# A change to a kernel

A Trainium2 kernel in raw Bass. Each change is traced through the code before it is run; then its result is given, and at the end why.

## The inputs

From the reference program:

~~~python
D_MODEL = 1024
BATCH = 1
SEQ = 512
DEPTH = 1
DEC_BATCH = 8
DEC_SEQ = 1
PAST_LEN = 2048
PAGE_SIZE = 128
MLA_HEADS = 8
D_NOPE = 128
D_ROPE = 64
D_QK = D_NOPE + D_ROPE
D_V = 128
D_LATENT = 512
ROPE_THETA = 10000.0
Q_BLOCK = 128
D_INNER = 2 * D_MODEL
SSM_HEADDIM = 64
SSM_HEADS = D_INNER // SSM_HEADDIM
SSM_GROUPS = 4
D_STATE = 128
CONV_W = 4
CONV_DIM = D_INNER + 2 * SSM_GROUPS * D_STATE
SSD_CHUNK = 128
PEER_HEADS = 8
N_KEYS = 128
N_EXPERTS = N_KEYS * N_KEYS
D_KEY = 256
PEER_TOPK = 16
TOK_BLOCK = 128
N_ADA = 6
EPS = 1e-6
IN_SPLITS = (MLA_HEADS * D_QK, D_LATENT, D_ROPE, D_INNER, CONV_DIM, SSM_HEADS, D_MODEL, D_MODEL)
IN_DIM = sum(IN_SPLITS)
IN_OFFSETS = tuple(int(v) for v in np.cumsum(IN_SPLITS)[:-1])
kernel_name = "hybrid_mla_ssd_peer_adaln_step"
~~~

The reference program's inputs, by name, type and shape:

~~~text
x_prompt: float32 [1, 512, 1024]
x_sample: float32 [8, 1, 1024]
c_prompt: float32 [1, 1024]
c_sample: float32 [8, 1024]
cache_ckv: float32 [1, 160, 128, 512]
cache_kpe: float32 [1, 160, 128, 64]
page_table: int32 [8, 16]
state_conv: float32 [1, 8, 3, 3072]
state_ssm: float32 [1, 8, 32, 64, 128]
w_ada: float32 [1, 1024, 6144]
b_ada: float32 [1, 6144]
g_mix: float32 [1, 1024]
w_in: float32 [1, 1024, 9312]
g_q: float32 [1, 192]
g_ckv: float32 [1, 512]
w_uk: float32 [1, 512, 8, 128]
w_uv: float32 [1, 512, 8, 128]
g_k: float32 [1, 192]
conv_w: float32 [1, 4, 3072]
conv_b: float32 [1, 3072]
dt_bias: float32 [1, 32]
a_log: float32 [1, 32]
d_skip: float32 [1, 32]
g_ssm: float32 [1, 2048]
w_br_a: float32 [1, 1024, 1024]
w_br_b: float32 [1, 2048, 1024]
w_out: float32 [1, 1024, 1024]
g_ffn: float32 [1, 1024]
peer_wq: float32 [1, 1024, 2048]
peer_keys1: float32 [1, 8, 128, 128]
peer_keys2: float32 [1, 8, 128, 128]
peer_u: float32 [1, 16384, 1024]
peer_v: float32 [1, 16384, 1024]
~~~

## The kernel

This version passes the check below. Parts that the changes do not touch are left out, as marked.

~~~python
from contextlib import ExitStack, contextmanager
import numpy as np
import concourse.bass as bass
from concourse import mybir
F32 = mybir.dt.float32
I32 = mybir.dt.int32
F32R = mybir.dt.float32r
U32 = mybir.dt.uint32
ALU = mybir.AluOpType
ACT = mybir.ActivationFunctionType
X = mybir.AxisListType.X
P = 128
D = 1024
KD = D // P
TP = 512
TS = 8
T = TP + TS
TT = TP // P
H = 8
NOPE, ROPE, DV, LAT = 128, 64, 128, 512
DQK = NOPE + ROPE
KL = LAT // P
PAST, PAGE = 2048, 128
NT = PAST // PAGE
DI, HD, SH, G, N = 2048, 64, 32, 4, 128
# ... lines 26 to 29 left out
PH, NK, DK, TK = 8, 128, 256, 16
SL = PH * TK
IN = H * DQK + LAT + ROPE + DI + CD + SH + 2 * D
EPS = 1e-6
HALF = T // 2
# ... lines 35 to 46 left out
    def sb(self, name, shape, dt=F32):
        return self.ctx.enter_context(self.nc.sbuf_tensor(f"{self.tag}_{name}", shape, dt))
# ... lines 49 to 54 left out
    before = nc.snapshot_sems()
# ... lines 56 to 79 left out
    def __init__(self, nc, m, A, K, columns, banks, group, more=()):
        self.A, self.K, self.columns, self.banks, self.group = A, K, columns, banks, group
# ... lines 82 to 84 left out
        self.quarters, self.bias = m.sb("quarters", [P, 2, group]), m.sb("bias", [TS + 1, 2, group])
# ... lines 86 to 88 left out
        at, n, b = self.columns[j], len(self.w), j % 2
# ... lines 90 to 118 left out
def conditioned(nc, A, K, S, h_hi, h_lo, ahead, W, ps, psP, spare, held):
    with ExitStack() as ctx:
# ... lines 121 to 126 left out
        squares, gain = (m.sb("squares", [P, D]), W.w[:, 1].rearrange("p k n -> p (k n)")), m.sb("gain", [P, KD])
        ss, ms, rms, rstd = (m.sb(n, [P, TT + 1]) for n in ("ss", "ms", "rms", "rstd"))
        mul, add, root_table = m.sb("mul", [P, KD, TS + 1]), m.sb("add", [P, KD, TS + 1]), m.sb("root_table", [P, 1])
# ... lines 130 to 173 left out
        def _(pe):
# ... lines 175 to 220 left out
            for k in range(KD):
# ... lines 222 to 225 left out
                for s in range(2):
                    cols = slice(s * HALF, (s + 1) * HALF)
# ... lines 228 to 345 left out
class ProjectionWeights:
# ... lines 347 to 351 left out
    def load(self, sp, first, end):
        for c in range(first, min(end, len(self.chunks))):
            if c >= 2:
                sp.wait_ge(self.lowered, c - 1)
            of = self.chunks[c]
# ... lines 357 to 373 left out
    def product(self, pe, out, c, h_hi, h_lo):
        pe.wait_ge(self.lowered, c + 1)
        for k in range(KD):
            for s in range(2):
                cols = slice(s * HALF, (s + 1) * HALF)
# ... lines 379 to 421 left out
        at = slice(half * KL // 2, (half + 1) * KL // 2)
# ... lines 423 to 428 left out
        for at in (0, ROPE):
# ... lines 430 to 453 left out
def attention(nc, A, K, L, I, proj, oT, spare, outs, yT, g_ssm, y_sq):
    with ExitStack() as ctx:
# ... lines 456 to 688 left out
        def _(act):
# ... lines 690 to 692 left out
            def squares(t):
# ... lines 694 to 700 left out
            def root(t):
                n = rows(t)
                act.wait_ge(k_meaned, t + 1)
                act.activation(root_k[0:n, :], ss[0:n, :], ACT.Sqrt, scale=1.0 / DQK, bias=K["eps"][0:n, :]).then_inc(k_rooted, 1)
# ... lines 705 to 714 left out
            def exponential(h, q):
                w = (q + 1) * P
                act.wait_ge(shifted, TT * h + AT[q] + 1)
                act.activation(probs[:, h % 2, PACK[q]:PACK[q] + w], bank[q][:, 0:w], ACT.Exp, bias=shift[:, q:q + 1], scale=rqs[:, q * H + h:q * H + h + 1],
                               accum_out=total[:, q:q + 1]).then_inc(exped, 1)
# ... lines 720 to 759 left out
            act.activation(root_q[:, :].rearrange("p (t i e) -> p t i e", t=TT, e=2), bank[6][:, :].rearrange("p (t i r) -> p t i r", t=TT, i=4)[:, :, :, 0:2], ACT.Sqrt,
                           scale=1.0 / DQK, bias=K["eps"][:, :]).then_inc(q_rooted, 1)
# ... lines 762 to 782 left out
        def _(dve):
            then = Chain(dve, chain)
            wide = lambda ap, k: ap.unsqueeze(2).to_broadcast([ap.shape[0], ap.shape[1], k])
# ... lines 786 to 797 left out
            def scale(t):
# ... lines 799 to 816 left out
                    then(dve.tensor_tensor(bank[q][:, w - P:w], bank[q][:, w - P:w], K["bias"][:, :], ALU.add))
# ... lines 818 to 905 left out
def convolution(nc, A, K, S, W, FIRST, h_hi, h_lo, proj, outs, psP, ps):
    with ExitStack() as ctx:
# ... lines 908 to 957 left out
        def _(act):
# ... lines 959 to 961 left out
            for c in range(KC + 1):
                if c < KC:
# ... lines 964 to 971 left out
                    act.activation(y[:, s, 0:TP], raw[:, s, 0:TP], ACT.Identity, scale=params[:, c, NR:NR + 1],
                                   bias=params[:, c, b0:b0 + 1])
                    act.activation(y[:, s, TP:], params[:, c, 0:NR:CW - 1], ACT.Identity, scale=params[:, c, NR:NR + 1],
                                   bias=params[:, c, b0:b0 + 1]).then_inc(began, 1)
# ... lines 976 to 978 left out
                if c and c % 4 == 0:
                    g = c // 4 - 1
                    cols = slice(g * 512, (g + 1) * 512)
# ... lines 982 to 1019 left out
def prompt_scan(nc, A, K, S, W, FIRST, h_hi, h_lo, proj, acs_dram, outs, shared, I, ps):
# ... lines 1021 to 1023 left out
    with ExitStack() as ctx:
# ... lines 1025 to 1034 left out
        to_end, end = m.sb("to_end", [P, SH]), m.sb("end", [P, SH])
# ... lines 1036 to 1059 left out
        TOKENS, CB, Y, GROWTH, USES = 0, 5, 6, 10, 14
# ... lines 1061 to 1163 left out
        def _(act):
# ... lines 1165 to 1171 left out
            def squares(first, end):
# ... lines 1173 to 1209 left out
        def _(dve):
# ... lines 1211 to 1221 left out
            for c in range(TT):
# ... lines 1223 to 1272 left out
                for g in range(G):
                    dve.wait_ge(grown, 4 * c + g + 1)
                    part, new = state[:, g * 512:(g + 1) * 512], bank_of(c, GROWTH + g)[:, :]
# ... lines 1276 to 1287 left out
def sample_scan(nc, A, K, S, W, FIRST, h_hi, h_lo, proj, acs_dram, outs, I, ps):
    ORDER = 9
    with ExitStack() as ctx:
# ... lines 1291 to 1297 left out
        bias, a_log = m.sb("bias", [SH, 1]), m.sb("a_log", [SH, 1])
# ... lines 1299 to 1307 left out
        wide = m.sb("wide", [P, 2 * G, P])
# ... lines 1309 to 1402 left out
        def _(dve):
# ... lines 1404 to 1410 left out
            dve.tensor_scalar(x[:, :], S["dt_raw"][:, :], bias[:, :], None, ALU.add).then_inc(biased, 1)
# ... lines 1412 to 1441 left out
            for b in range(TS):
                at = {seq: c for c, seq in sequence_at.items()}[b]
                dve.tensor_copy(wide[:, :, :], S["x"][:, XB:XB + 2 * G, TP + b:TP + b + 1].to_broadcast([P, 2 * G, P])).then_inc(widened, 1)
# ... lines 1445 to 1468 left out
def merge(nc, A, K, proj, x, x_lo, mT, parts, ada_dram):
    with ExitStack() as ctx:
# ... lines 1471 to 1474 left out
        wide = lambda name: A[name].rearrange("l (k p) n -> p (l k) n", p=P)
        W = ProjectionWeights(nc, m, [wide(name)[:, k:k + KD, d * P:(d + 1) * P] for d in range(KD) for name, k in (("w_br_a", 0), ("w_br_b", 0), ("w_br_b", KD))])
        gate, part = m.sb("gate", [P, 2, 2, T]), m.sb("part", [P, 2, TP])
# ... lines 1478 to 1554 left out
        def _(dve):
# ... lines 1556 to 1567 left out
            for d in range(KD):
# ... lines 1569 to 1580 left out
                dve.tensor_tensor(part[:, b, :], psA[:, b, :], gate[:, b, 0, 0:TP], ALU.mult).then_inc(parted, 1)
# ... lines 1582 to 1585 left out
                dve.tensor_tensor(mT[:, d, :], part[:, b, :], gate_b[:, 0:TP], ALU.add).then_inc(used, 1)
            add_row(ROWS - 1)
GS = 4
UR, VR, NPG = 6, 7, 24
LAG, BEHIND = 7, 6
PAGE_LAG = 5
# ... lines 1592 to 1596 left out
NSLOT, EXTRA = TT * SL, TK // 2
# ... lines 1598 to 1600 left out
def after(eng, sem, n):
    if n > 0:
        eng.wait_ge(sem, n)
def search_buffers(m):
    return {"s2": m.sb("s2", [P, 2, NK]), "v": m.sb("v16", [P, 2, TK]), "at": m.sb("at", [P, 2, TK], U32),
            "cand": m.sb("cand", [P, TK, TK]), "cand2": m.sb("cand2", [P, TK, TK]),
            "best": m.sb("best", [P, TK]), "j": m.sb("j", [P, TK], U32), "part": m.sb("part", [P, 2, TK], U32), "hot": m.sb("hot", [P, 2, TK, TK]), "picked": m.sb("picked", [P, 2, TK]),
            "low": m.sb("low", [P, UNITS + 1]), "total": m.sb("total", [P, UNITS + 1]),
            "count_i": m.sb("count_i", [P, TK], I32), "count": m.sb("count", [P, TK])}
def search_part(dve, find, found, exped, chosen, i, p, s, ids):
    s2, v, at, cand, cand2, best, j, part, hot, picked, count = (find[k] for k in (
        "s2", "v", "at", "cand", "cand2", "best", "j", "part", "hot", "picked", "count"))
    flat = lambda tile: tile[:, :, :].rearrange("p a b -> p (a b)")
    wide = [P, 2, TK, TK]
    after(dve, found, FOUND * i + p)
    if p == 0:
        after(dve, chosen, i)
        dve.max(v[:, 0, 0:8], s[:, 0, :])
        dve.max(v[:, 1, 0:8], s[:, 1, :]).then_inc(found, 1)
    elif p == 1:
        for side in range(2):
            dve.max_index(at[:, side, 0:8], v[:, side, 0:8], s[:, side, :])
            last = dve.match_replace(s2[:, side, :], v[:, side, 0:8], s[:, side, :], BIG)
        last.then_inc(found, 1)
    elif p == 2:
        dve.max(v[:, 0, 8:16], s2[:, 0, :])
        dve.max(v[:, 1, 8:16], s2[:, 1, :]).then_inc(found, 1)
    elif p == 3:
        dve.max_index(at[:, 0, 8:16], v[:, 0, 8:16], s2[:, 0, :])
        dve.max_index(at[:, 1, 8:16], v[:, 1, 8:16], s2[:, 1, :]).then_inc(found, 1)
    elif p == 4:
        dve.tensor_tensor(cand[:, :, :], v[:, 0, :].unsqueeze(2).to_broadcast([P, TK, TK]),
                          v[:, 1, :].unsqueeze(1).to_broadcast([P, TK, TK]), ALU.add).then_inc(found, 1)
    elif p == 5:
        after(dve, exped, i)
        dve.max(best[:, 0:8], flat(cand)).then_inc(found, 1)
    elif p == 6:
        dve.max_index(j[:, 0:8], best[:, 0:8], flat(cand))
        dve.match_replace(flat(cand2), best[:, 0:8], flat(cand), BIG).then_inc(found, 1)
    elif p == 7:
        dve.max(best[:, 8:16], flat(cand2)).then_inc(found, 1)
    elif p == 8:
        dve.max_index(j[:, 8:16], best[:, 8:16], flat(cand2)).then_inc(found, 1)
    elif p == 9:
        dve.tensor_scalar(part[:, 0, :], j[:, :], 4, None, ALU.logical_shift_right)
        dve.tensor_scalar(part[:, 1, :], j[:, :], TK - 1, None, ALU.bitwise_and).then_inc(found, 1)
    elif p == 10:
        dve.tensor_tensor(hot[:, :, :, :], part[:, :, :].unsqueeze(3).to_broadcast(wide),
                          count[:, :].unsqueeze(1).unsqueeze(1).to_broadcast(wide), ALU.is_equal).then_inc(found, 1)
    elif p == 11:
        dve.tensor_tensor(hot[:, :, :, :], hot[:, :, :, :], at[:, :, :].unsqueeze(2).to_broadcast(wide), ALU.mult).then_inc(found, 1)
    elif p == 12:
        dve.tensor_reduce(picked[:, :, :], hot[:, :, :, :], X, ALU.add).then_inc(found, 1)
    else:
        dve.scalar_tensor_tensor(ids, picked[:, 0, :], float(NK), picked[:, 1, :], ALU.mult, ALU.add).then_inc(chosen, 1)
def experts(nc, A, K, L, parts, shared, D_, outs):
    with ExitStack() as ctx:
        m = Mem(nc, ctx, "mix")
        h2, gate2 = m.sb("h2", [P, 2, D]), m.sb("gate2", [P, D])
        ids, gate = m.sb("ids", [P, TT, SL], I32), m.sb("gate", [P, TT, SL])
        dots, coef = m.sb("dots", [P, 2, SL]), m.sb("coef", [P, 2, SL])
# ... lines 1662 to 1667 stand in the diff
        part_sum, share, o_raw = m.sb("part_sum", [P, H]), m.sb("share", [P, H]), m.sb("o_raw", [P, LAT])
        newpad, sel, kpe_sq = m.sb("newpad", [P, TS, H]), m.sb("sel", [P, H]), m.sb("kpe_sq", [P, ROPE])
        warm = m.sb("warm", [P, 64])
        table = m.sb("table", [1, PAGES], I32)
        q_pair = m.sb("q_pair", [2 * ROPE, TS, 2, H])
        mine, mineT = m.sb("mine", [P, TS]), m.sb("mineT", [TS, P // TS, TS])
        oT_s, mT_s, h2T_s = m.sb("oT_s", [P, H, WIDE]), m.sb("mT_s", [P, KD, WIDE]), m.sb("h2T_s", [P, KD, WIDE])
        ss_s, ms_s, rms_s, rstd_s = (m.sb(n, [TS, 1]) for n in ("ss_s", "ms_s", "rms_s", "rstd_s"))
        s_s = m.sb("s_s", [P, 2, NK])
        ids_s, gate_s = m.sb("ids_s", [P, TK], I32), m.sb("gate_s", [P, TK])
# ... lines 1678 to 1680 left out
        v, u = m.sb("v", [P, VR, D]), m.sb("u", [P, UR, D])
        xt, mul2, add2 = [flat2(sc[:, 8 + 4 * b:12 + 4 * b]) for b in range(2)], flat2(sc[:, 16:20]), flat2(sc[:, 20:24])
        gate1, gain2 = flat2(sc[:, 24:28]), flat2(sc[:, 28:32])
        squares, w_hi = gain2, v[:, VR - 4:VR, :]
        mT = shared[:, :].rearrange("p (k t) -> p k t", k=KD)
        with ExitStack() as early:
# ... lines 1687 to 1689 left out
            w_lo = e.sb("w_lo", [P, KD // 2, D])
# ... lines 1691 to 1706 left out
        add_s = h2[0:TS, 0, :]
# ... lines 1708 to 1716 left out
        keys_s = shared[:, 0:2048].rearrange("p (s h n) -> p s h n", s=2, h=PH)
        keysT_s = shared[:, 2048:4096].rearrange("p (j n) -> p j n", j=2 * PH)
        pair = [m.ps(f"pair{b}", [P, 2, 512]) for b in range(4)]
        bank = [pair[b // 2][:, b % 2, :] for b in range(8)]
        psT, psK, psN, psO = bank[0], bank[1], (bank[2], bank[3], bank[4]), bank[5]
# ... lines 1722 to 1728 stand in the diff
        normed, h2_turned, h2_copied, h2_stored = S("normed"), S("h2_turned"), S("h2_copied"), S("h2_stored")
        wq_in, keys_in = [S(f"wq_in{b}") for b in range(2)], [S(f"keys_in{b}") for b in range(2)]
        keys_turned, keys_copied, q_summed, q_copied, scored, s_copied = (S(n) for n in (
            "keys_turned", "keys_copied", "q_summed", "q_copied", "scored", "s_copied"))
        counted, zeroed, found, lowest, exped, inverted, chosen = (S(n) for n in ("counted", "zeroed", "found", "lowest", "exped", "inverted", "chosen"))
        u_in, u_used = [S(f"u_in{k}") for k in range(UR)], [S(f"u_used{k}") for k in range(UR)]
# ... lines 1735 to 1753 left out
        wide = lambda name: A[name].rearrange("l (k p) n -> p (l k) n", p=P)
# ... lines 1755 to 1768 left out
        FIRST = 3
# ... lines 1770 to 1780 left out
        end = [page_slot[(q + 1) * NT - 1] + PAGE_LAG for q in range(TS)]
# ... lines 1782 to 1804 left out
        def _(sp):
            x_rows = A["x_prompt"].rearrange("b (t p) d -> t p (b d)", p=P)
            for c in range(2):
                if c:
                    sp.dma_start(xt[0], x_rows[0]).then_inc(x_in[0], 16)
                    sp.dma_start(gate1, ada_row(2)).then_inc(gate1p_in, 16)
                for j, part in enumerate((w_lo, w_hi)):
                    sp.dma_start(part[:, :, c * 512:(c + 1) * 512], wide("w_out")[:, 4 * j:4 * j + 4, c * 512:(c + 1) * 512]).then_inc(wo_in[2 * c + j], 16)
            sp.dma_start(gain2, A["g_ffn"].to_broadcast([P, D])).then_inc(gain_in, 16)
            sp.dma_start(mul2, ada_row(4)).then_inc(gain_in, 16)
            sp.dma_start(add2, ada_row(3)).then_inc(add_in, 16)
            def query_weights(n):
# ... lines 1817 to 1824 left out
                sp.dma_start(wq[:, n % 2], wide("peer_wq")[:, :, h * WQ:(h + 1) * WQ]).then_inc(wq_in[n % 2], 16)
            def rows_out(t):
                sp.wait_ge(x1_made, t + 1)
                sp.dma_start(D_["x1"][t], xt[t % 2]).then_inc(x1_stored[t % 2], 16)
                sp.wait_ge(normed, t + 1)
                if t < 2:
                    sp.wait_ge(x1_stored[t % 2], 16)
                    sp.dma_start(xt[t % 2], x_rows[t + 2]).then_inc(x_in[t + 2], 16)
                else:
                    sp.dma_start(D_["h2"][t], xt[t % 2]).then_inc(h2_stored, 16)
            query_weights(0)
            sp.dma_start(xt[1], x_rows[1]).then_inc(x_in[1], 16)
            query_weights(1)
            sp.dma_start(table[:, :], A["page_table"].rearrange("b n -> (b n)").unsqueeze(0)).then_inc(table_in, 16)
# ... lines 1839 to 1846 left out
            sp.wait_ge(res_summed, 2 * TT)
# ... lines 1848 to 1862 left out
            for g in range(SHARED, PAGES):
# ... lines 1864 to 1867 left out
                if g == PAGES - 24:
                    sp.wait_ge(found, FOUND * 16)
# ... lines 1870 to 1872 left out
            sp.dma_start(w_a[:, 0:4, :], wide("w_br_a")[:, 0:4, :]).then_inc(a_in, 16)
            sp.wait_ge(found, FOUND * 24)
# ... lines 1875 to 1877 left out
            sp.dma_start(gain_s, A["g_ffn"].to_broadcast([TS, D])).then_inc(scale_in, 16)
            sp.wait_ge(found, FOUND * 28)
# ... lines 1880 to 1882 left out
            sp.dma_start(w_out_lo[:, :, :], wide("w_out")[:, 0:KD // 2, :]).then_inc(out_in, 16)
            sp.wait_ge(weighed, TS)
            sp.dma_start(w_a[:, 4:8, :], wide("w_br_a")[:, 4:8, :]).then_inc(a_in, 16)
            sp.dma_start(w_out_hi, wide("w_out")[:, KD // 2:KD, :]).then_inc(out_in, 16)
            sp.wait_ge(muls_made, 1)
            sp.dma_start(add_s, ada_s(3)).then_inc(shift_in, 16)
            for c, (used, n) in enumerate(((valued, 1), (a_used, 2), (a_used, 2), (out_used, 2))):
                sp.wait_ge(used, n)
                sp.dma_start(wq_s[c], wide("peer_wq")[:, :, c * 512:(c + 1) * 512]).then_inc(wqs_in, 16)
# ... lines 1892 to 1896 left out
        def _(pool):
            def hold(sem, value):
                pool.wait_ge(sem, value)
                pool.sem_inc(held, 1)
            pool.iota(find["count_i"][:, :], pattern=[[1, TK]], base=0, channel_multiplier=0).then_inc(counted, 1)
            pool.memset(s[:, :, :], 0.0).then_inc(zeroed, 1)
            pool.memset(newpad[:, :, :], NEG).then_inc(zeroed, 1)
            for tile in (oT_s, mT_s, h2T_s):
                pool.memset(tile[:, :, :], 0.0).then_inc(zeroed, 1)
            pool.memset(q_pair[:, :, :, :], 0.0).then_inc(pair_zeroed, 1)
            for x in range(NSLOT + EXTRA + BEHIND):
                if x == TAIL + 8:
# ... lines 1909 to 1915 stand in the diff
                    if x >= UR:
                        hold(u_used[x % UR], x // UR)
                    at = ids[:, x // SL, x % SL:x % SL + 1] if x < NSLOT else ids_half[:, x - NSLOT:x - NSLOT + 1]
                    pool.indirect_dma_start(u[:, x % UR, :], None, u_rows, bass.IndirectOffsetOnAxis(at, 0)).then_inc(u_in[x % UR], 16)
                for y in rows_at(x):
                    if y == VR - 4:
                        hold(res_summed, 2 * TT)
                    if y >= VR:
                        hold(v_used[y % VR], y // VR)
                    at = ids[:, y // SL, y % SL:y % SL + 1] if y < NSLOT else ids_half[:, y - NSLOT:y - NSLOT + 1]
# ... lines 1926 to 1939 stand in the diff
                    pe.wait_ge(normed, t + 1)
                if t == 1:
                    pe.wait_ge(q_copied, 2 * FIRST)
                for c in range(2):
                    if t == 0:
                        pe.wait_ge(half_normed, c + 1)
                    after(pe, h2_copied, 2 * (t - 1) + c + 1)
# ... lines 1947 to 1949 left out
            def choose(n):
                tiles = steps[n][1]
                cols = slice(tiles[0] * P, (tiles[-1] + 1) * P)
                w = len(tiles) * P
                pe.wait_ge(keys_in[n % 2], 32 * (n // 2 + 1))
                after(pe, keys_copied, n)
                to = bank[5 if n < FIRST else 1]
                for side in range(2):
# ... lines 1958 to 1967 stand in the diff
                pe.wait_ge(q_copied, 2 * n + 2)
                after(pe, s_copied, scores_before[n])
                for t in tiles:
                    for side in range(2):
                        last = pe.matmul(bank[4 + t // 2][:, (t % 2) * 2 * NK + side * NK:(t % 2) * 2 * NK + (side + 1) * NK],
                                         qT[:, side, (t - tiles[0]) * P:(t - tiles[0] + 1) * P], keysT[:, n % 2, side, :], start=True, stop=True)
# ... lines 1974 to 1982 stand in the diff
            for t in range(2, TT):
                residual(t, 0)
                residual(t, 1)
            for t in range(1, TT):
                turn_rows(t)
            for n in range(FIRST, len(steps)):
                choose(n)
            def turn(g):
                r = ring(g)
                pe.wait_ge(page_in[r // 4], 128 * (g // NPG + 1))
                after(pe, copied, g)
# ... lines 1994 to 1996 left out
                if g % 2 == 0:
                    after(pe, rope_copied, g // 2)
                    pe.transpose(psK[:, 0:P], rope_pair(g), K["ident"][:, :]).then_inc(rope_turned, 1)
            def page_bank(g, j):
# ... lines 2001 to 2011 left out
                after(pe, drained, 3 * (g - 1) + j + 1)
# ... lines 2013 to 2038 left out
            for x in range(XEND):
# ... lines 2040 to 2136 left out
                for side in range(2):
                    if x == TAIL + 34 + side:
                        pe.wait_ge(qs_spread, 4)
                        flat = q_wide[:, side].rearrange("p h e -> p (h e)")
                        for h in range(PH):
                            last = pe.matmul(bank[3][:, side * NK:(side + 1) * NK], flat[:, h * P:(h + 1) * P], keysT_s[:, 2 * h + side, :],
# ... lines 2143 to 2145 left out
        def _(act):
            warmed = (warm[:, n:n + 1] for n in range(64))
            def exponential(i):
                low = find["low"][:, i:i + 1]
                to = gate[:, i // PH, i % PH * TK:(i % PH + 1) * TK] if i < UNITS else gate_s[:, :]
                act.wait_ge(found, FOUND * i + BEST)
                act.activation(low, find["best"][:, 0:1], ACT.Copy, scale=-1.0).then_inc(lowest, 1)
                act.wait_ge(lowest, i + 1)
# ... lines 2154 to 2164 stand in the diff
                after(act, scored, n - 1)
                act.activation(keysT[:, n % 2].rearrange("p s n -> p (s n)"), bank[5 if n < FIRST else 1][:, 0:2 * P], ACT.Copy).then_inc(keys_copied, 1)
            def queries_copy(n):
                w = len(steps[n][1]) * P
                after(act, scored, n)
                for side in range(2):
                    act.wait_ge(q_summed, 2 * n + side + 1)
                    act.activation(qT[:, side, 0:w], bank[2 + side][:, 0:w], ACT.Copy).then_inc(q_copied, 1)
            def scores_copy(n):
                h = steps[n][0]
                act.wait_ge(scored, n + 1)
                if n == FIRST:
                    act.wait_ge(h2_stored, 16 * (TT - 2))
                for ts in score_groups[n]:
                    lo, c = ts[0], ts[0] // 2
                    cols = slice(lo % 2 * 2 * NK, (lo % 2 + len(ts)) * 2 * NK)
                    act.activation(score_rows[:, lo:lo + len(ts), h], bank[4 + c][:, cols].rearrange("p (t s n) -> p t s n", t=len(ts), s=2), ACT.Copy).then_inc(s_copied, 1)
            def rows_copy(t):
                for c in range(2):
# ... lines 2184 to 2190 stand in the diff
                queries_copy(n)
                scores_copy(n)
                if n == 0:
                    exponential(0)
            root(1)
            def page_copy(g):
                act.wait_ge(turned, g + 1)
                after(act, keyed, 3 * (g - 1))
# ... lines 2199 to 2202 left out
            def page_squares(g, j):
                b, t, odd = g // NT, g % NT, g // NT % 2
                if j == 0:
                    after(act, meaned, b - 1)
                    after(act, drained, 3 * g)
                    act.activation(kpe_sq[:, :], rope_rows(g), ACT.Square, accum_out=kss[:, b % 2, t:t + 1])
                act.wait_ge(keyed, 3 * g + j + 1)
                for h in range(3 * j, min(3 * j + 3, H)):
                    at = (3 * QW if j == 0 else 0) + (h - 3 * j) * NOPE
                    last = act.activation(psN[j][:, at:at + NOPE], psN[j][:, at:at + NOPE], ACT.Square, accum_out=ss[:, b % 2, t, h:h + 1])
# ... lines 2213 to 2217 left out
            for x in range(XEND):
                if x % GS == GS - 1 and x < NSLOT:
                    half, at = x // SL % 2, x % SL - (GS - 1)
                    act.wait_ge(u_used[x % UR], x // UR + 1)
# ... lines 2222 to 2252 left out
                for q in ending(x, 1):
                    act.wait_ge(meaned, q + 1)
                    act.activation(rstd[:, :, :], rstd[:, :, :], ACT.Sqrt, scale=1.0 / DQK, bias=K["eps"][:, :]).then_inc(rooted, 1)
                    act.activation(next(warmed), K["eps"][:, :], ACT.Gelu)
                for q in ending(x, 8):
                    act.wait_ge(lowered, q + 1)
                    act.activation(s[:, :, 0:H], s[:, :, 0:H], ACT.Exp, scale=SCALE).then_inc(exped_p, 1)
# ... lines 2260 to 2263 left out
                for t in range(TT):
                    if x == (t + 1) * SL:
                        act.wait_ge(u_used[(x - 1) % UR], (x - 1) // UR + 1)
                        act.wait_ge(x1_stored[t % 2], 16 * (t // 2 + 1))
                        act.dma_start(h2[:, t % 2, :], D_["x1"][t]).then_inc(x1b_in, 16)
                    if x == (t + 1) * SL + LAG + 2:
                        act.wait_ge(y_made, t + 1)
                        act.dma_start(outs["y_p"][0, t * P:(t + 1) * P, :], h2[:, t % 2, :]).then_inc(y_stored, 16)
                    if x == (t + 1) * SL + LAG + 12 and t + 2 < TT:
                        act.wait_ge(y_stored, 16 * (t + 1))
                        act.dma_start(h2[:, t % 2, :], D_["h2"][t + 2]).then_inc(h2_in, 16)
# ... lines 2275 to 2284 left out
                if x == TAIL + 18:
                    act.wait_ge(x1s_made, 1)
                    act.activation(pair[0][0:TS].rearrange("p c n -> p (c n)"), x1s[:, :], ACT.Square, accum_out=ss_s[:, :]).then_inc(squared_s, 1)
                if x == TAIL + 20:
                    act.wait_ge(meaned_s, 1)
                    act.activation(rms_s[:, :], ms_s[:, :], ACT.Sqrt).then_inc(rooted_s, 1)
# ... lines 2291 to 2308 left out
                if x == TAIL + 36:
                    act.wait_ge(ss_scored, 2)
                    act.activation(s_s[:, :, :], bank[3][:, 0:2 * NK].rearrange("p (s n) -> p s n", s=2), ACT.Copy).then_inc(ss_copied, 1)
                if x == SAMPLE_SEARCH + 5:
                    exponential(UNITS)
                if NSLOT <= x < NSLOT + EXTRA and x % GS == GS - 1:
                    k = x - NSLOT - (GS - 1)
                    act.wait_ge(u_used[x % UR], x // UR + 1)
                    act.activation(coef_s[:, k:k + GS], coef_s[:, k:k + GS], ACT.Gelu).then_inc(gelued_s, 1)
            for c in range(2):
                cols = slice(c * 512, (c + 1) * 512)
                act.wait_ge(ys_made, c + 1)
                act.dma_start(outs["y_s"].rearrange("b t d -> (b t) d")[:, cols], x1s[:, cols]).then_inc(ys_stored, 16)
# ... lines 2322 to 2324 left out
        def _(dve):
            then = Chain(dve, chain)
            dve.wait_ge(counted, 1)
            dve.tensor_copy(find["count"][:, :], find["count_i"][:, :])
            dve.wait_ge(zeroed, 5)
            dve.tensor_copy(newpad[0:TS, :, :], L["new"][:, :, :])
            dve.tensor_reduce(sel[:, :], K["ident"][:, :].rearrange("p (g r) -> p r g", g=4)[:, 0:H, :], X, ALU.add)
            dve.tensor_reduce(mine[:, :], K["ident"][:, :].rearrange("p (j b) -> p b j", b=TS), X, ALU.add)
            dve.tensor_copy(mineT[:, :, :], K["ident"][0:TS, 0:TS].unsqueeze(1).to_broadcast([TS, P // TS, TS]))
            def residual(t):
                flat = pair[3 - 3 * (t % 2)][:, :, :].rearrange("p c n -> p (c n)")
                dve.wait_ge(gate1p_in, 16)
                dve.wait_ge(x_in[t], 16)
                dve.wait_ge(res_summed, 2 * t + 2)
                then(dve.tensor_tensor(flat, flat, gate1, ALU.mult))
                dve.tensor_tensor(xt[t % 2], xt[t % 2], flat, ALU.add).then_inc(x1_made, 1)
            def norm(t):
                to = h2[:, t, :] if t < 2 else xt[t % 2]
                dve.wait_ge(rooted2, t + 1)
                then(dve.reciprocal(rstd2[:, t:t + 1], rms2[:, t:t + 1]))
                dve.wait_ge(add_in, 16)
                if t >= 2:
# ... lines 2347 to 2352 stand in the diff
                cols = slice(c * 512, (c + 1) * 512)
# ... lines 2354 to 2372 stand in the diff
                if i < UNITS:
                    search_part(dve, find, found, exped, chosen, i, p, score_of(i), ids[:, i // PH, i % PH * TK:(i % PH + 1) * TK])
                else:
# ... lines 2376 to 2381 stand in the diff
                t, r = x // SL, x % VR
                c = coef[:, t % 2, x % SL:x % SL + 1]
                dve.wait_ge(v_in[r], 16 * (x // VR + 1))
                if x % SL == 0:
                    after(dve, y_made, t)
                    if t == 0:
                        dve.wait_ge(x1_made, 3)
# ... lines 2389 to 2392 left out
            def finish(t):
# ... lines 2394 to 2397 left out
                dve.tensor_tensor(h2[:, t % 2, :], h2[:, t % 2, :], acc, ALU.add).then_inc(y_made, 1)
            for x in range(XEND):
# ... lines 2400 to 2406 left out
                for q in ending(x, 0):
                    dve.wait_ge(drained, 3 * NT * (q + 1))
                    dve.tensor_tensor(rstd[:, :, :], ss[:, q % 2], kss[:, q % 2].unsqueeze(2).to_broadcast([P, NT, H]), ALU.add).then_inc(meaned, 1)
                    then(dve.tensor_tensor(latent(q), latent(q), turned_part(q), ALU.add))
                for q in ending(x, 3):
# ... lines 2412 to 2416 left out
                    dve.tensor_reduce(top[:, :], s[:, :, 0:H].rearrange("p t h -> p h t"), X, ALU.max).then_inc(topped, 1)
# ... lines 2418 to 2421 left out
                for q in ending(x, 8):
                    dve.wait_ge(top_spread, q + 1)
                    dve.tensor_tensor(s[:, :, 0:H], s[:, :, 0:H], psO[:, 128:128 + H].unsqueeze(1).to_broadcast([P, NT + 1, H]), ALU.subtract).then_inc(lowered, 1)
                for q in ending(x, 10):
                    dve.wait_ge(exped_p, q + 1)
                    dve.tensor_reduce(part_sum[:, :], s[:, :, 0:H].rearrange("p t h -> p h t"), X, ALU.add).then_inc(sums_made, 1)
# ... lines 2428 to 2430 left out
                for q in ending(x, 19):
                    dve.wait_ge(o_turned, q + 1)
                    dve.wait_ge(shared, q + 1)
                    dve.tensor_tensor(L["o_lat"][:, q, :].rearrange("p (k h) -> p k h", h=H), psO[:, 0:KL * H].rearrange("p (k h) -> p k h", h=H),
                                      share[:, :].unsqueeze(1).to_broadcast([P, KL, H]), ALU.mult).then_inc(o_made, 1)
# ... lines 2436 to 2455 left out
                if x == TAIL + 19:
                    dve.wait_ge(squared_s, 1)
                    dve.tensor_scalar(ms_s[:, :], ss_s[:, :], 1.0 / D, EPS, ALU.mult, ALU.add).then_inc(meaned_s, 1)
# ... lines 2459 to 2473 left out
                if x == SAMPLE_SEARCH + PARTS // 2:
                    dve.wait_ge(chosen, UNITS + 1)
                    dve.wait_ge(exped, UNITS + 1)
                    dve.reciprocal(find["total"][:, UNITS:UNITS + 1], find["total"][:, UNITS:UNITS + 1]).then_inc(inverted, 1)
                    for lo, hi, cols in ((0, P // 2, slice(0, EXTRA)), (P // 2, P, slice(EXTRA, TK))):
                        dve.tensor_copy(ids_half[lo:hi, :], ids_s[lo:hi, cols]).then_inc(halved, 1)
                        then(dve.tensor_copy(gate_half[lo:hi, :], gate_s[lo:hi, cols]))
                if x < NSLOT + EXTRA:
                    t, slot, r = x // SL, x % SL, x % UR
                    dve.wait_ge(u_in[r], 16 * (x // UR + 1))
                    if x < NSLOT:
                        if slot == 0 and t >= 2:
                            dve.wait_ge(h2_in, 16 * (t - 1))
                        dve.tensor_tensor_reduce(u[:, r, :], u[:, r, :], h2[:, t % 2, :], 1.0, 0.0, ALU.mult, ALU.add, dots[:, t % 2, slot:slot + 1]).then_inc(u_used[r], 1)
# ... lines 2488 to 2492 left out
                if x >= GS + 2 and (x - GS - 2) % GS == 0:
                    g = (x - GS - 2) // GS
                    half, at = g * GS // SL % 2, g * GS % SL
                    if g < NSLOT // GS:
                        dve.wait_ge(gelued, g + 1)
                        unit = g * GS // TK
                        if at % TK == 0:
                            dve.wait_ge(exped, unit + 1)
                            dve.reciprocal(find["total"][:, unit:unit + 1], find["total"][:, unit:unit + 1]).then_inc(inverted, 1)
# ... lines 2502 to 2504 left out
                if NSLOT <= x - GS - 1 < NSLOT + EXTRA and (x - GS - 1) % GS == 0:
# ... lines 2506 to 2510 left out
                    dve.tensor_tensor(coefs[:, k:k + GS, :], mine[:, :].unsqueeze(1).to_broadcast([P, GS, TS]),
                                      coef_s[:, k:k + GS].unsqueeze(2).to_broadcast([P, GS, TS]), ALU.mult).then_inc(weighted_s, 1)
# ... lines 2513 to 2520 left out
            for c in range(2):
                cols = slice(c * 512, (c + 1) * 512)
                dve.wait_ge(mixed_s, c + 1)
                then(dve.tensor_tensor(gate2_s[:, cols], pair[2][0:TS, c, :], gate2_s[:, cols], ALU.mult))
                dve.tensor_tensor(x1s[:, cols], x1s[:, cols], gate2_s[:, cols], ALU.add).then_inc(ys_made, 1)
def step(nc, A, outs, D_):
    with ExitStack() as whole:
        m = Mem(nc, whole, "all")
        K = {name: m.sb(name, shape) for name, shape in (
            ("ident", [P, P]), ("ones", [P, P]), ("eps", [P, 1]))}
# ... lines 2531 to 2534 left out
        with ExitStack() as front:
# ... lines 2536 to 2546 left out
            with ExitStack() as part:
                part.enter_context(own_semaphores(nc))
# ... lines 2549 to 2552 left out
                W = ProjectionWeights(nc, n, [tuple(view[:, :, a:a + ROPE] for a in at) if isinstance(at, tuple) else view[:, :, at:at + P] for at in columns])
# ... lines 2554 to 2570 left out
            with ExitStack() as part:
                part.enter_context(own_semaphores(nc))
# ... lines 2573 to 2575 left out
        with ExitStack() as part:
            part.enter_context(own_semaphores(nc))
# ... lines 2578 to 2625 left out
~~~

## The check

Each version is built for the chip and then run in the instruction-level simulator with its race detector on. The run must end, and the outputs must be finite and agree with the reference within bounds. A version can fail by a data race, a semaphore race, a deadlock, NaN or inf, wrong values, a read of memory that it has not written, or a refusal by the build. The simulator fills memory that was never written with NaN and refuses most reads of bytes that still belong to an earlier tile. The race detector takes semaphore waits and drains, with what follows from them, as order. Queue order serves between TensorE's matmuls and transposes, except in the row-tile case below; on another engine it does not order a compute instruction's write after an earlier compute instruction's read, whatever the distance. It also counts as data races, when nothing orders them, two engines on one PSUM bank and 32-partition quadrant, reads included; two matmuls from different row tiles of one tiling mode into one bank and quadrant; and two Pool instructions in which different Q7 cores both read or both write the same 16 partitions, the cores being counted from each operand's start partition. A wait on an engine's compute instruction covers its earlier compute instructions. Most reads of SBUF or PSUM bytes last written under another tensor's name are refused, padding included.

## Change 1, to the kernel above

~~~diff
--- before.py
+++ after.py
@@ -1662,6 +1662,7 @@
         sc = m.sb("sc", [P, UNITS, 2, NK])
         find = search_buffers(m)
         ss2, ms2, rms2, rstd2 = (m.sb(n, [P, TT]) for n in ("ss2", "ms2", "rms2", "rstd2"))
+        halves2 = m.sb("halves2", [P, 4])
         ss, kss, raw = m.sb("ss", [P, 2, NT, H]), m.sb("kss", [P, 2, NT]), m.sb("raw", [P, 2, NT // 2, 4, H])
         rstd, s = m.sb("rstd", [P, NT, H]), m.sb("s", [P, NT + 1, 32])
         top, top_row, diag8 = m.sb("top", [P, H]), m.sb("top_row", [H, 1]), m.sb("diag8", [H, H])
@@ -1722,7 +1723,7 @@
         acc = pair[3][:, :, :].rearrange("p c n -> p (c n)")
         S = m.sem
         x_in, x1_stored, wo_in = [S(f"x_in{t}") for t in range(TT)], [S(f"x1_stored{b}") for b in range(2)], [S(f"wo_in{j}") for j in range(4)]
-        half_normed = S("half_normed")
+        half_normed, half_made, half_squared, first_chosen = S("half_normed"), S("half_made"), S("half_squared"), S("first_chosen")
         gate1p_in, res_summed, x1_made, mul_made = S("gate1p_in"), S("res_summed"), S("x1_made"), S("mul_made")
         gain_in, add_in, const_in, table_in, wx_in = S("gain_in"), S("add_in"), S("const_in"), S("table_in"), S("wx_in")
         squared2, rooted2, chain = S("squared2"), S("rooted2"), S("chain")
@@ -1909,7 +1910,11 @@
                     hold(weighed, TS)
                     pool.memset(q_wide[:, :, :, :], 0.0).then_inc(wide_zeroed, 1)
                 if x < NSLOT + EXTRA:
-                    if x % TK == 0 and x < NSLOT:
+                    if x == 0:
+                        hold(first_chosen, 1)
+                    elif x == TK // 2:
+                        hold(chosen, 1)
+                    elif x % TK == 0 and x < NSLOT:
                         hold(chosen, x // TK + 1)
                     if x == NSLOT:
                         hold(halved, 2)
@@ -1926,14 +1931,15 @@
                     pool.indirect_dma_start(v[:, y % VR, :], None, v_rows, bass.IndirectOffsetOnAxis(at, 0)).then_inc(v_in[y % VR], 16)
         @block.tensor
         def _(pe):
-            def residual(t, c):
+            def residual(t, c, first=0, end=KD):
                 if t >= 2 and c == 0:
                     pe.wait_ge(x1_made, t - 1)
-                for k in range(KD):
+                for k in range(first, end):
                     if t == 0 and k % 4 == 0:
                         pe.wait_ge(wo_in[2 * c + k // 4], 16)
                     last = pe.matmul(pair[3 - 3 * (t % 2)][:, c, :], mT[:, k, t * P:(t + 1) * P], wo_k(k)[:, c * 512:(c + 1) * 512], start=(k == 0), stop=(k == KD - 1))
-                last.then_inc(res_summed, 1)
+                if end == KD:
+                    last.then_inc(res_summed, 1)
             def turn_rows(t):
                 src = h2[:, t, :] if t < 2 else xt[t % 2]
                 if t:
@@ -1958,10 +1964,12 @@
                     last = pe.transpose(to[:, side * P:(side + 1) * P], keys[:, n % 2, side, :], K["ident"][:, :])
                 last.then_inc(keys_turned, 1)
                 pe.wait_ge(wq_in[n % 2], 16 * (n // 2 + 1))
-                pe.wait_ge(h2_copied, 2 if n < FIRST else 2 * TT)
+                pe.wait_ge(h2_copied, 1 if n == 0 else 2 if n < FIRST else 2 * TT)
                 for side in range(2):
                     after(pe, q_copied, 2 * (n - 1) + side + 1)
                     for k in range(KD):
+                        if n == 0 and k == KD // 2:
+                            pe.wait_ge(h2_copied, 2)
                         last = pe.matmul(bank[2 + side][:, 0:w], wq[:, n % 2, k, side * P:(side + 1) * P], h2T[:, k, cols], start=(k == 0), stop=(k == KD - 1))
                     last.then_inc(q_summed, 1)
                 pe.wait_ge(keys_copied, n + 1)
@@ -1974,9 +1982,10 @@
                 last.then_inc(scored, 1)
             residual(0, 0)
             residual(0, 1)
-            residual(1, 0)
+            residual(1, 0, 0, KD // 2)
             turn_rows(0)
             choose(0)
+            residual(1, 0, KD // 2, KD)
             residual(1, 1)
             choose(1)
             choose(2)
@@ -2154,11 +2163,10 @@
                 act.activation(to, find["best"][:, :], ACT.Exp, bias=low, accum_out=find["total"][:, i:i + 1]).then_inc(exped, 1)
             def root(t):
                 act.wait_ge(x1_made, t + 1)
-                if t:
-                    act.wait_ge(mul_made, 1)
-                after(act, squared2, t)
-                act.activation(squares if t else u[:, UR - 1, :], xt[t % 2], ACT.Square, accum_out=ss2[:, t:t + 1]).then_inc(squared2, 1)
-                act.wait_ge(squared2, t + 1)
+                act.wait_ge(mul_made, 1)
+                after(act, squared2, t - 1)
+                act.activation(squares, xt[t % 2], ACT.Square, accum_out=ss2[:, t:t + 1]).then_inc(squared2, 1)
+                act.wait_ge(squared2, t)
                 act.activation(rms2[:, t:t + 1], ss2[:, t:t + 1], ACT.Sqrt, scale=1.0 / D, bias=K["eps"][:, :]).then_inc(rooted2, 1)
             def keys_copy(n):
                 act.wait_ge(keys_turned, n + 1)
@@ -2184,7 +2192,15 @@
                     act.wait_ge(h2_turned, 2 * t + c + 1)
                     act.activation(h2T[:, 4 * c:4 * c + 4, t * P:(t + 1) * P], bank[2 + c][:, :].rearrange("p (k n) -> p k n", k=4), ACT.Copy).then_inc(h2_copied, 1)
             act.activation(ms2[:, 0:1], K["eps"][:, :], ACT.Sqrt)
-            root(0)
+            for c in range(2):
+                act.wait_ge(half_made, c + 1)
+                act.activation(u[:, UR - 1 - c, 0:512], xt[0][:, c * 512:(c + 1) * 512], ACT.Square, accum_out=halves2[:, c:c + 1]).then_inc(half_squared, 1)
+                if c == 0:
+                    act.wait_ge(half_squared, 1)
+                    act.activation(halves2[:, 2:3], halves2[:, 0:1], ACT.Identity, scale=1.0 / D, bias=K["eps"][:, :]).then_inc(half_squared, 1)
+                else:
+                    act.wait_ge(half_squared, 3)
+                    act.activation(rms2[:, 0:1], halves2[:, 1:2], ACT.Sqrt, scale=1.0 / D, bias=halves2[:, 2:3]).then_inc(rooted2, 1)
             rows_copy(0)
             for n in range(FIRST):
                 keys_copy(n)
@@ -2347,6 +2363,8 @@
                     dve.wait_ge(x1_stored[t % 2], 32)
                 then(dve.scalar_tensor_tensor(to, xt[t % 2], rstd2[:, t:t + 1], mul2, ALU.mult, ALU.mult))
                 dve.tensor_tensor(to, to, add2, ALU.add).then_inc(normed, 1)
+            dve.wait_ge(gain_in, 32)
+            dve.scalar_tensor_tensor(mul2, mul2, 1.0, gain2, ALU.add, ALU.mult).then_inc(mul_made, 1)
             dve.wait_ge(gate1p_in, 16)
             dve.wait_ge(x_in[0], 16)
             for c in range(2):
@@ -2354,19 +2372,31 @@
                 dve.wait_ge(res_summed, c + 1)
                 then(dve.tensor_tensor(pair[3][:, c, :], pair[3][:, c, :], gate1[:, cols], ALU.mult))
                 last = dve.tensor_tensor(xt[0][:, cols], xt[0][:, cols], pair[3][:, c, :], ALU.add)
+                last.then_inc(half_made, 1)
+                dve.wait_ge(half_made, c + 1)
+                dve.wait_ge(mul_made, 1)
+                last = dve.tensor_tensor(h2[:, 0, cols], xt[0][:, cols], mul2[:, cols], ALU.mult)
             last.then_inc(x1_made, 1)
-            dve.wait_ge(gain_in, 32)
-            dve.scalar_tensor_tensor(mul2, mul2, 1.0, gain2, ALU.add, ALU.mult).then_inc(mul_made, 1)
+            dve.wait_ge(x1_made, 1)
             dve.wait_ge(rooted2, 1)
             then(dve.reciprocal(rstd2[:, 0:1], rms2[:, 0:1]))
             dve.wait_ge(add_in, 16)
-            dve.wait_ge(mul_made, 1)
             for c in range(2):
                 cols = slice(c * 512, (c + 1) * 512)
-                then(dve.scalar_tensor_tensor(h2[:, 0, cols], xt[0][:, cols], rstd2[:, 0:1], mul2[:, cols], ALU.mult, ALU.mult))
-                last = dve.tensor_tensor(h2[:, 0, cols], h2[:, 0, cols], add2[:, cols], ALU.add)
-                last.then_inc(half_normed, 1)
+                dve.scalar_tensor_tensor(h2[:, 0, cols], h2[:, 0, cols], rstd2[:, 0:1], add2[:, cols], ALU.mult, ALU.add).then_inc(half_normed, 1)
+            dve.wait_ge(half_normed, 2)
             dve.sem_inc(normed, 1)
+            def first_ids():
+                few, wide = slice(0, TK // 2), [P, 2, TK // 2, TK]
+                dve.wait_ge(found, 7)
+                dve.tensor_scalar(find["part"][:, 0, few], find["j"][:, few], 4, None, ALU.logical_shift_right)
+                then(dve.tensor_scalar(find["part"][:, 1, few], find["j"][:, few], TK - 1, None, ALU.bitwise_and))
+                then(dve.tensor_tensor(find["hot"][:, :, few, :], find["part"][:, :, few].unsqueeze(3).to_broadcast(wide),
+                                       find["count"][:, :].unsqueeze(1).unsqueeze(1).to_broadcast(wide), ALU.is_equal))
+                then(dve.tensor_tensor(find["hot"][:, :, few, :], find["hot"][:, :, few, :], find["at"][:, :, :].unsqueeze(2).to_broadcast(wide), ALU.mult))
+                then(dve.tensor_reduce(find["picked"][:, :, few], find["hot"][:, :, few, :], X, ALU.add))
+                dve.scalar_tensor_tensor(ids[:, 0, few], find["picked"][:, 0, few], float(NK), find["picked"][:, 1, few], ALU.mult, ALU.add).then_inc(first_chosen, 1)
+                dve.wait_ge(first_chosen, 1)
             def search(i, p):
                 if p == 0 and i < UNITS:
                     dve.wait_ge(s_copied, scores_ready[i // PH, i % PH])
@@ -2376,6 +2406,8 @@
                     search_part(dve, find, found, exped, chosen, i, p, s_s, ids_s[:, :])
             for p in range(PARTS):
                 search(0, p)
+                if p == 6:
+                    first_ids()
             residual(1)
             dve.wait_ge(const_in, 16)
             def add(x):
~~~

### Trace

1. Hunks in order.
   - `halves2` [P,4] is added.
   - Semaphores `half_made`, `half_squared` and `first_chosen` are added.
   - Pool: gather x=0 holds on `first_chosen` 1, x=8 on `chosen` 1, later units as before.
   - PE: `residual(1, 0)` is split at k=4 around `turn_rows(0)` and `choose(0)`, and the `h2_copied` wait of step 0 is split.
   - ACT: `root` loses its t=0 case. A two-half square goes into `u[:, 5, 0:512]` and `u[:, 4, 0:512]`, with Identity and Sqrt through `halves2`.
   - DVE: `mul2` is made first, `h2[:, 0]` is premultiplied, and the norm becomes one op per half.
   - DVE: `first_ids` runs after part 6 of search 0 and writes `ids[:, 0, 0:8]`.

2. PE split. The first piece runs k=0..3 into `pair[0][:, 0, :]`, bank 0, with start at k=0. The second runs k=4..7 with start false and stop at 7. Does anything between touch bank 0? The copy after `turn_rows(0)` reads `bank[2 + c]`, the keys go to bank 5, the queries to banks 2 and 3, and scores to `bank[4 + t // 2]`. Accumulation bits are cleared per bank and quadrant, so bank 0 keeps its partial sum. `res_summed` still rises 1,2,3,4, because only `end == KD` increments it.

3. Step 0 queries with `h2_copied` at 1. Side 0 writes bank 2, whose ACT read is the copy that raised the count to 1. k=0..3 read `h2T[:, 0:4]`, written by that copy. At k=4 the wait for 2 covers `h2T[:, 4:8]` and the read of bank 3, before side 1 writes bank 3. Ordered.

4. ACT halves. c=0: the square raises `half_squared` to 1, the wait is 1, and Identity makes it 2. c=1: the square makes it 3, the wait is 3, then Sqrt reads `halves2[:, 1:2]` and `[:, 2:3]`. All increments come from ACT in order, so no other increment can meet a wait. Columns 0, 1 and 2 are each written before being read. The value is sqrt(s1/D + s0/D + eps), the right one. The bias and scale forms are legal.

5. `root(t)` for t=1: `mul_made` 1 precedes overwriting `gain2`, and `squared2` goes to 1 and is waited at 1. For t=2, `after(act, squared2, 1)` and a final wait at 2. The counts agree with the missing t=0 increment.

6. DVE norm of tile 0. `mul2` waits `gain_in` 32. `xt[0]` half c is written with `half_made` c+1 and waited, along with `mul_made`, before the multiply into `h2`. The last multiply raises `x1_made` to 1, and a wait on it covers both halves. Then `rooted2` 1, the reciprocal through the chain, `add_in`, and x·mul2·rstd + add2 follow. The result is the old formula reassociated. `half_normed` 2 is waited before `sem_inc(normed, 1)`. The reload of `xt[0]` follows `normed` 1, which follows ACT's square through `rooted2`.

7. ACT writes u slots 5 and 4. Could a gather meet them? The gathers follow `first_chosen`, DVE reached that after waiting `rooted2` 1, and Sqrt follows both squares. This is ordered. Any other early user of `u[:, 4]` is in lines left out.

8. Inside `first_ids`: part 6 raises `found` to 7 and it is waited, so `j[:, 0:8]` and `at` are complete. Each op that feeds another goes through `then`, and the first shift is covered by the wait on the later one. The final `wait_ge(first_chosen, 1)` covers them before parts 7 to 13 rewrite `part`, `hot` and `picked`. Those scratch tiles are safe on DVE.

9. Pool side. At x=0 `hold(first_chosen, 1)` passes. x=0..5 need no `u_used`, since `if x >= UR` starts at 6. So six `indirect_dma_start` calls read `ids[:, 0, 0:1]` to `ids[:, 0, 5:6]` as offsets. The next hold on `chosen` is at x=8, and x=6 waits for `u_used[0]` 1, raised in the later DVE loop. Those six reads are therefore released before search 0 is finished.

10. Does DVE write those bytes again? The loop continues with `search(0, p)` for p=7 onwards. `search_part` and the call in `search` are unchanged: they pass `ids[:, i // PH, i % PH * TK:(i % PH + 1) * TK]`, which for i=0 is `ids[:, 0, 0:16]`. The final part does `dve.scalar_tensor_tensor(ids, picked[:, 0, :], ...)` with `chosen` incremented. It covers columns 0 to 7 as well as 8 to 15, hence the columns that the gathers read.

11. Is there an edge from the Pool reads to that write? The waits on DVE between `first_chosen` and the final part are `after(dve, found, FOUND * i + p)`, values 7 to 13, all raised by DVE itself. The `exped` wait in part 5 is for 0 and sits earlier. No wait on `u_in`, `held` or any Pool increment stands there. `u_in` is first waited in the XEND loop, after all parts. `first_chosen` orders the first write before the reads, not the reads before the second write. The Trainium skill's overview says engines are independent and unsynchronised access to the same memory is a hazard. The rewritten integers are equal, so values would survive, but the two accesses remain unordered.

12. Remaining places. The x=8 hold adds one `held` increment; consumers of `held`, if any, are in lines left out. At x=16 the wait is `chosen` 2, right for unit 1. `halves2` adds only 16 bytes per partition before padding. No wait cycle appears: the early hold depends on DVE parts that never wait on Pool gathers.

13. Weighing. Arithmetic, PSUM use and semaphore counts close. One fault is left: DVE's rewrite of `ids[:, 0, 0:8]` in the last part of search 0 against Pool's offset reads for x=0..5. No wait on any schedule orders them, so the forecast is a data race on `ids`. The remaining doubt is whether the offset read is tracked to its end.

Verdict before the run: it fails with a data race (chance of passing: 10 in 100).

### Result

The version failed with a data race.

~~~text
RaceCondition: Single-core race (core 0)
WRITE(mix_ids) without proper synchronization with prior op READ(mix_ids) that updates mix_u_in0 to 16, but this WRITE only waited on mix_u_in0 >= 0 since its last clear or decrement (37 increments before that are not counted).
Prior Instruction I-12873 :  PL DMACopy out=[dt.float32@mix_u_set:[[6144, 128], [1, 1024]]] in=[dt.float32@in_peer_u_set:[[1024, 16384], [1, 1024]], dt.int32@mix_ids_set:[[512, 128], [1, 1]], R[Pool_last_index_12871]] queue=qPoolDynamic mode=Copy oob_is_err=True cce_op=AluOpType.bypass single_packet=False ant_dge_precooked=False  update:S[mix_u_in0]+=16
Current Instruction I-25413 : DVE TensorScalarPtr wait:S[mix_found]>=13 out=[dt.int32@mix_ids_set:[[512, 128], [1, 16]]] in=[dt.float32@mix_picked_set:[[32, 128], [1, 16]], 128, dt.float32@mix_picked_set+16:[[32, 128], [1, 16]]] op0=AluOpType.mult reverse0=False op1=AluOpType.add reverse1=False apply_transpose=False is_tensor_scalar_addr=False is_scalar_tensor_tensor=True is_tensor_tensor_scan=False negate_second_output=False  update:S[mix_chosen]++1
~~~

## Trying a fix

Steps 10 and 11 found it: the `mix_ids` write at `mix_found` 13 spans `[1, 16]`, while the unwaited `mix_u_in0` gather reads column 0. The first unit's last part must write only columns 8 to 15; waiting for gathers instead would couple the search to DMA completion.

~~~diff
--- before.py
+++ after.py
@@ -1653,5 +1653,6 @@
         dve.tensor_reduce(picked[:, :, :], hot[:, :, :, :], X, ALU.add).then_inc(found, 1)
     else:
-        dve.scalar_tensor_tensor(ids, picked[:, 0, :], float(NK), picked[:, 1, :], ALU.mult, ALU.add).then_inc(chosen, 1)
+        few = slice(TK // 2 if i == 0 else 0, TK)
+        dve.scalar_tensor_tensor(ids[:, few], picked[:, 0, few], float(NK), picked[:, 1, few], ALU.mult, ALU.add).then_inc(chosen, 1)
 def experts(nc, A, K, L, parts, shared, D_, outs):
     with ExitStack() as ctx:
~~~

Columns 0 to 7 of unit 0 now have one writer, `first_ids`, ordered before the gathers by `first_chosen`; columns 8 to 15 still precede `chosen` 1, held at x=8. Other units, the sample search included, keep all sixteen columns, and no semaphore count changes. The remaining risk is a second fault behind the first, likely in the left-out consumers of `held` or early users of `u[:, 4]`. Chance of passing: 83 in 100.

The patched version passed the check.

The run confirms that the narrowed write ends the race; the patched version was not run on a chip. It cures the fault, adds no wait and keeps the early gathers. The tries' "must write only columns 8 to 15" is too strong, since a wait for those gathers would also order the write. Parts 9 to 12 still recompute columns 0 to 7 for unit 0, work that could be trimmed. The forecast's risk guessed at left-out lines.

## Why change 1 failed

The deciding rule, from the message, is that a write must be ordered after a prior DMA's read of the same bytes, for example by a wait on that DMA's semaphore or by one that follows from it. Before the change, x=0 held on `chosen` 1, raised by search 0's only write of `ids`.

On a chip the missing order is real, but by the code the rewrite stores equal integers computed from the same `j`, `at` and `count`, so likely only the checker objects (not run).

The trace in hindsight. The forecast was right, and steps 9 to 11 decided it. The message confirms that a gather's offset read is tracked, the doubt left in step 13. Step 7 on `u[:, 4]` and step 12 on consumers of `held` rested on lines left out. The patched version changes only the last search part, so its pass suggests that neither is a fault under this check.

To carry over. When a change publishes part of a result early to another engine, check whether the old code that makes the full result still writes the published columns, and whether anything orders the early reads before that second write, even if the values are equal.
